# A change to a kernel

A Trainium2 kernel in Tile for eight cores. Each change is traced through the code before it is run; then its result is given, and at the end why.

## The reference

~~~python
import jax, jax.numpy as jnp
from jax import lax
import numpy as np
D_MODEL = 2048
BATCH = 1
SEQ = 256
DEPTH = 2
W_CONV = D_MODEL // 2
HEAD_DIM = 64
N_Q_HEADS = (D_MODEL // 2) // HEAD_DIM
N_KV_HEADS = N_Q_HEADS // 4
GQA_GROUP = N_Q_HEADS // N_KV_HEADS
W_ATT = N_Q_HEADS * HEAD_DIM
W_KV = N_KV_HEADS * HEAD_DIM
W_MIX = W_CONV + W_ATT
IN_SPLITS = [W_CONV, W_CONV, W_CONV, W_ATT, W_KV, W_KV, W_ATT]
W_IN = sum(IN_SPLITS)
CONV_WIDTH = 31
CONV_PAD = CONV_WIDTH // 2
WINDOW = 128
BLK = 128
NUM_BUCKETS = 32
MAX_DISTANCE = 128
PLE_DIM = 256
EPS = 1e-6
NEG = -1e30
kernel_name = "hybrid_conv_swa_parallel_encoder"
def _rmsnorm(x, g):
    xf = x.astype(jnp.float32)
    y = xf * lax.rsqrt(jnp.mean(xf * xf, axis=-1, keepdims=True) + EPS)
    return (y * g.astype(jnp.float32)).astype(x.dtype)
def _layernorm(x, g, b):
    xf = x.astype(jnp.float32)
    mu = jnp.mean(xf, axis=-1, keepdims=True)
    xc = xf - mu
    y = xc * lax.rsqrt(jnp.mean(xc * xc, axis=-1, keepdims=True) + EPS)
    return (y * g.astype(jnp.float32) + b.astype(jnp.float32)).astype(x.dtype)
def _t5_band_buckets():
    q_off = np.arange(BLK)[:, None]
    k_off = np.arange(3 * BLK)[None, :] - BLK
    rel = k_off - q_off
    half = NUM_BUCKETS // 2
    ret = (rel > 0).astype(np.int32) * half
    n = np.abs(rel)
    max_exact = half // 2
    large = max_exact + (np.log(np.maximum(n, 1) / max_exact)
                         / np.log(MAX_DISTANCE / max_exact)
                         * (half - max_exact)).astype(np.int32)
    large = np.minimum(large, half - 1)
    ret = ret + np.where(n < max_exact, n, large)
    return ret.astype(np.int32), (n <= WINDOW)
def _band_bias(rel_bias):
    buckets, band = _t5_band_buckets()
    bias = jnp.take(rel_bias.astype(jnp.float32), jnp.asarray(buckets), axis=0)
    bias = jnp.transpose(bias, (2, 0, 1))
    bias = jnp.where(jnp.asarray(band)[None], bias, NEG)
    return bias.reshape(N_KV_HEADS, GQA_GROUP, BLK, 3 * BLK)
def _window_attention(q, k, v, bias_band, sink):
    B, S = q.shape[0], q.shape[1]
    nb = S // BLK
    scale = HEAD_DIM ** -0.5
    k_pad = jnp.pad(k, ((0, 0), (BLK, BLK), (0, 0), (0, 0)))
    v_pad = jnp.pad(v, ((0, 0), (BLK, BLK), (0, 0), (0, 0)))
    sink_f = sink.astype(jnp.float32).reshape(N_KV_HEADS, GQA_GROUP, 1)
    key_off = jnp.arange(3 * BLK) - BLK
    def one_block(b):
        start = b * BLK
        qb = lax.dynamic_slice_in_dim(q, start, BLK, axis=1)
        kb = lax.dynamic_slice_in_dim(k_pad, start, 3 * BLK, axis=1)
        vb = lax.dynamic_slice_in_dim(v_pad, start, 3 * BLK, axis=1)
        s = jnp.einsum('bqkgd,bskd->bkgqs', qb, kb,
                       preferred_element_type=jnp.float32) * scale + bias_band
        kpos = start + key_off
        valid = (kpos >= 0) & (kpos < S)
        s = jnp.where(valid, s, NEG)
        m = jnp.maximum(jnp.max(s, axis=-1), sink_f)
        e = jnp.exp(s - m[..., None])
        denom = jnp.sum(e, axis=-1) + jnp.exp(sink_f - m)
        pr = (e / denom[..., None]).astype(vb.dtype)
        return jnp.einsum('bkgqs,bskd->bqkgd', pr, vb)
    out = lax.map(one_block, jnp.arange(nb))
    return jnp.moveaxis(out, 0, 1).reshape(B, S, W_ATT)
def _conformer_conv(a_val, a_glu, conv_w, conv_b, cln_g, cln_b):
    a = a_val * jax.nn.sigmoid(a_glu)
    y = lax.conv_general_dilated(
        a, conv_w[:, None, :].astype(a.dtype), window_strides=(1,),
        padding=[(CONV_PAD, CONV_PAD)], dimension_numbers=('NWC', 'WIO', 'NWC'),
        feature_group_count=W_CONV) + conv_b
    y = _layernorm(y, cln_g, cln_b)
    return jax.nn.silu(y)
def setup_float32(seed: int = 0) -> dict:
    key = jax.random.key(0)
    ks = jax.random.split(key, 16)
    f32 = jnp.float32
    nrm = lambda k, shp, s: (jax.random.normal(k, shp, f32) * s)
    return {
        "x": nrm(ks[0], (BATCH, SEQ, D_MODEL), 1.0),
        "p": nrm(ks[1], (DEPTH, BATCH, SEQ, PLE_DIM), 1.0),
        "norm_g": 1.0 + nrm(ks[2], (DEPTH, D_MODEL), 0.02),
        "w_in": nrm(ks[3], (DEPTH, D_MODEL, W_IN), D_MODEL ** -0.5),
        "conv_w": nrm(ks[4], (DEPTH, CONV_WIDTH, W_CONV), CONV_WIDTH ** -0.5),
        "conv_b": nrm(ks[5], (DEPTH, W_CONV), 0.02),
        "cln_g": 1.0 + nrm(ks[6], (DEPTH, W_CONV), 0.02),
        "cln_b": nrm(ks[7], (DEPTH, W_CONV), 0.02),
        "sink": nrm(ks[8], (DEPTH, N_Q_HEADS), 0.5),
        "rel_bias": nrm(ks[9], (NUM_BUCKETS, N_Q_HEADS), 0.5),
        "w_out": nrm(ks[10], (DEPTH, W_MIX, D_MODEL), W_MIX ** -0.5),
        "w_pe": nrm(ks[11], (DEPTH, PLE_DIM, D_MODEL), PLE_DIM ** -0.5),
        "pe_g": 1.0 + nrm(ks[12], (DEPTH, D_MODEL), 0.02),
        "w_pg": nrm(ks[13], (DEPTH, D_MODEL, D_MODEL), D_MODEL ** -0.5),
        "final_g": 1.0 + nrm(ks[14], (D_MODEL,), 0.02),
    }
def reference_float32(x, p, norm_g, w_in, conv_w, conv_b, cln_g, cln_b, sink, rel_bias,
              w_out, w_pe, pe_g, w_pg, final_g):
    B, S, _ = x.shape
    bias_band = _band_bias(rel_bias)
    offs = np.cumsum(IN_SPLITS)[:-1].tolist()
    h = x
    for i in range(DEPTH):
        hn = _rmsnorm(h, norm_g[i])
        u = hn @ w_in[i]
        a_val, a_glu, a_z, q, k, v, b_z = jnp.split(u, offs, axis=-1)
        ya = _conformer_conv(a_val, a_glu, conv_w[i], conv_b[i], cln_g[i], cln_b[i])
        ya = ya * jax.nn.silu(a_z)
        q = q.reshape(B, S, N_KV_HEADS, GQA_GROUP, HEAD_DIM)
        k = k.reshape(B, S, N_KV_HEADS, HEAD_DIM)
        v = v.reshape(B, S, N_KV_HEADS, HEAD_DIM)
        yb = _window_attention(q, k, v, bias_band, sink[i]) * jax.nn.silu(b_z)
        h = h + jnp.concatenate([ya, yb], axis=-1) @ w_out[i]
        e = _rmsnorm(p[i] @ w_pe[i], pe_g[i])
        h = h + e * jax.nn.sigmoid(h @ w_pg[i])
    return _rmsnorm(h, final_g)
_drawn_inputs = setup_float32
def setup_float32(seed=0):
    import zlib
    import numpy as np
    out = dict(_drawn_inputs(seed))
    spreads = {}
    factors = {'norm_g': 6.237,
     'conv_b': 4.911,
     'cln_g': 8.0,
     'cln_b': 8.0,
     'sink': 8.0,
     'pe_g': 23.48,
     'final_g': 7.728}
    for name, (base, spread) in spreads.items():
        noise = np.random.default_rng([zlib.crc32(name.encode()), seed]).standard_normal(out[name].shape)
        drawn = base * np.exp(spread * noise) if base else spread * noise
        out[name] = __import__('jax').numpy.asarray(drawn.astype(out[name].dtype))
    for name, factor in factors.items():
        out[name] = (out[name] * factor).astype(out[name].dtype)
    return out
def setup_inputs():
    return {k: jnp.asarray(v).astype(jnp.bfloat16) for k, v in setup_float32(0).items()}
def reference(**inputs):
    out = reference_float32(**{k: v.astype(jnp.float32) for k, v in inputs.items()})
    return jax.tree.map(lambda v: v.astype(jnp.bfloat16), out)
~~~

## The kernel

This version passes the check below. Parts that the changes do not touch are left out, as marked.

~~~python
import numpy as np
import concourse.bass as bass
from concourse import mybir
from concourse.replica_groups import get_hbm_peer
BF = mybir.dt.bfloat16
F32 = mybir.dt.float32
FH = mybir.dt.float16
ALU = mybir.AluOpType
ACT = mybir.ActivationFunctionType
AX = mybir.AxisListType
ENG = mybir.EngineType
EPS = 1e-6
TAPS = (24, 22)
NEG = -1e30
SEG_OFF = {"val": 0, "glu": 1024, "z": 2048, "q": 3072, "k": 4096, "v": 4352, "bz": 4608}
SLOT = {"glu": 0, "val": 256, "q": 512, "bz": 768, "z": 1024, "k": 1280, "v": 1344}
def input_shard_spec():
    return {}
def _bucket_table():
    rel = np.arange(512) - 255
    half, max_exact = 16, 8
    ret = (rel > 0).astype(np.int32) * half
# ... lines 23 to 32 left out
def kernel(tc, ins, outs):
    with tc.manual_schedule(engines={ENG.PE, ENG.DVE, ENG.Activation, ENG.SP, ENG.Pool}):
        _kernel(tc, ins, outs)
def _kernel(tc, ins, outs):
    nc = tc.nc
    sp = nc.sync
    V, A, P, T = nc.vector, nc.scalar, nc.gpsimd, nc.tensor
    out = outs[0]
    x, p = ins["x"], ins["p"]
    with tc.sbuf_pool(name="sb", bufs=1) as sb, tc.psum_pool(name="ps", bufs=8) as pp, \
            tc.tile_pool(name="dr", bufs=1, space=bass.MemoryType.DRAM) as dr:
        def ps(shape=(128, 512), dtype=F32):
            return pp.tile(list(shape), dtype, name="ps", tag="ps")
        def new(nm, shape, dt=F32, tag=None):
            return sb.tile(list(shape), dt, name=nm, tag=tag or nm)
        pt = new("pt", [128, 4, 256], BF)
        rng = new("rng", [16, 128], BF)
        A.dma_start(out=rng[:], in_=ins["norm_g"][0].rearrange("(k c) -> k c", c=128))
        pid = sp.partition_id()
        par, pair = pid % 2, pid // 2
        acore = A.partition_id()
        aeven = acore % 2
        apar = (1 - aeven) * 256
        xh = new("xh", [128, 2, 1024], BF)
        xsr = new("xsr", [128, 2])
        sp.dma_start(out=xh[:, 0, :], in_=x[0, 0:128, bass.ds(par * 1024, 1024)])
        A.dma_start(out=xh[:, 1, :], in_=x[0, 128:256, bass.ds(aeven * 1024, 1024)])
        L2 = range(2)
        xr1 = [[new(f"xr1_{l}{i}", [128, 256], FH) for i in L2] for l in L2]
        xr2 = [new(f"xr2_{l}", [128, 2, 256], F32) for l in L2]
        xr3 = [new(f"xr3_{l}", [128, 256], FH) for l in L2]
        xr4 = [new(f"xr4_{l}", [128, 256], FH) for l in L2]
        mixA = [[new(f"mixA{l}{t}", [128, 8, 128], FH) for t in L2] for l in L2]
        mixB = [[new(f"mixB{l}{t}", [128, 8, 128], FH) for t in L2] for l in L2]
        hma = [[[new(f"hma{l}{t}{j}", [128, 8, 128], FH) for j in L2] for t in L2] for l in L2]
        he = [new(f"he{t}", [128, 8, 128], FH) for t in L2]
        fin = [[new(f"fin{t}{c}", [128, 8, 128], FH) for c in L2] for t in L2]
        fst = [new(f"fst{t}", [128, 8, 2]) for t in L2]
        hst = new("hst", [128, 8, 2])
        est_all = new("est_all", [128, 8, 4])
        lst_all = [new(f"lsta{l}", [128, 8, 4]) for l in L2]
        shared = [t[:] for t in [xsr] + xr1[0] + xr1[1] + xr2 + xr3 + xr4 + mixB[0] + mixB[1] + mixA[0] + mixA[1] + hma[0][0] + hma[0][1] + hma[1][0] + hma[1][1] + he
                  + fin[0] + fin[1] + fst + [hst, est_all] + lst_all]
        wz = new("wz", [128, 512], BF)
        V.memset(wz[:], 0.0)
        warm = new("warm", [128, 1])
        A.activation(out=warm[:], in_=wz[:, 0:1], func=ACT.Tanh)
        idf = new("idf", [128, 128])
        V.memset(idf[:], 0.0)
        P.affine_select(out=idf[:], in_=idf[:], compare_op=ALU.not_equal, fill=1.0, base=0,
                        pattern=[[-1, 128]], channel_multiplier=1)
        idb = new("idb", [128, 128], BF)
        V.tensor_copy(out=idb[:], in_=idf[:])
        wp = ps()
        for _ in range(9):
            T.matmul(wp[:], lhsT=wz[:, 0:128], rhs=wz[:], start=True, stop=True)
        vpar = V.partition_id() % 2
        chain = []
        def load(out_, in_, depth=None):
            d = sp.dma_start(out=out_, in_=in_)
            if depth and len(chain) >= depth:
                tc.add_manual_dep(d.ins, chain[-depth].ins.name,
                                  mybir.DependencyInfo(mybir.DependencyClass.Sync, mybir.DependencyReason.DATA),
                                  reason="bound the loads queued ahead of an exchange")
            chain.append(d)
        win = [new(f"win{l}", [128, 8, 1408], BF, tag=f"win{l}") for l in L2]
        def load_win(l, seg, parts=1, depth=None, only=None):
            w = 64 if seg in "kv" else 256
            src = ins["w_in"][l].rearrange("(k p) c -> p k c", p=128)
            cs = bass.ds(pair * w + SEG_OFF[seg], w)
            n = 8 // parts
            for i in range(parts) if only is None else [only]:
                if l == 0:
                    s_ = src[:, bass.ds(par * 8 + i * n, n), cs]
                else:
                    s_ = ins["w_in"][l].rearrange("(r j p) c -> p r j c", p=128, j=2)[:, i * n:(i + 1) * n, bass.ds(par, 1), cs]
                    s_ = s_.rearrange("p r j c -> p (r j) c")
                load(win[l][:, i * n:(i + 1) * n, SLOT[seg]:SLOT[seg] + w], s_, depth)
        rcw = new("rcw", [62, 128], BF)
        rows = new("rows", [128, 128], BF)
        V.memset(rows[:], 0.0)
        rb = new("rb", [33, 2], BF)
        V.memset(rb[:], 1.0)
        bt = new("btab", [33, 512], BF)
        bt_d = nc.inline_tensor(_bucket_table(), name="bucket_tab")
        sink = new("sink", [128, 4], BF)
        cs128, cs2 = bass.ds(pid * 128, 128), bass.ds(pid * 2, 2)
        sp.dma_start(out=rcw[:], in_=ins["conv_w"][:, :, cs128].rearrange("l k c -> (l k) c"))
        sp.dma_start(out=rb[0:32, :], in_=ins["rel_bias"][:, cs2])
        P.dma_start(out=bt[:], in_=bt_d[:])
        load_win(0, "glu", 2)
        load_win(0, "val")
        load_win(0, "k")
        load_win(0, "v")
        ppid = P.partition_id()
        pcs128, pcs2 = bass.ds(ppid * 128, 128), bass.ds(ppid * 2, 2)
        for i, nm in enumerate(("conv_b", "cln_g", "cln_b")):
            P.dma_start(out=rows[2 * i:2 * i + 2, :], in_=ins[nm][:, pcs128])
        P.dma_start(out=rows[6:8, :], in_=ins["pe_g"][0].rearrange("(k c) -> k c", c=128)[pcs2, :])
# ... lines 132 to 135 left out
        pegr, fgr = new("pegr", [128, 256], BF), new("fgr", [128, 256], BF)
        cs256 = bass.ds(pid * 256, 256)
        xo = new("xo", [128, 2, 256], BF)
        idh = new("idh", [128, 128], FH)
        V.tensor_copy(out=idh[:], in_=idf[:])
        idb2 = new("idb2", [128, 128], BF)
        V.tensor_scalar(out=idb2[:], in0=idf[:], scalar1=0.5, scalar2=None, op0=ALU.mult)
        onesb = new("onesb", [128, 1], BF)
        V.memset(onesb[:], 1.0)
# ... lines 145 to 152 left out
        V.tensor_copy(out=selK[:, 64:128], in_=idb[:, 0:64])
        V.tensor_copy(out=selV[:], in_=idb[:, 64:128])
        with tc.collective(replica_groups=[list(range(8))], shared_outs=shared, sems=39) as cc:
            sems = list(cc.sems)
            def gather(dst, src, repeat="R p f -> S p R f", rearrange=None):
                s = sems.pop(0)
                inc = cc.remote_dma_broadcast_einops(dst[:], src, remote_sem=s, repeat=repeat if not rearrange else None,
                                                     rearrange=rearrange)
                cc.wait_inc(s, inc, acquire=[dst[:]])
            def swap(dst, src):
                s = sems.pop(0)
                for arm in tc.SwitchCoreId([ENG.Pool], n=128):
                    peer = get_hbm_peer(arm.pa)
                    cc.remote_dma(dst[:], src[:], remote_sem=s, pid=peer.peer_pid, routing_id=peer.peer_routing_id,
                                  dma_engine_mask=peer.peer_dma_mask)
                cc.wait_inc(s, 16, acquire=[dst[:]])
            def rsqrt_cols(nm, ssum, n, scale):
                tmp = new(nm + "_t", [128, n])
                V.tensor_scalar(out=tmp[:], in0=ssum, scalar1=scale, scalar2=EPS, op0=ALU.mult, op1=ALU.add)
                dst = new(nm, [128, n])
                P.tensor_tensor(out=dst[:], in0=tmp[:], in1=mhalf[:, 0:n], op=ALU.pow)
                return dst
            def rowcast(bc, src, ident):
                for i in range(src.shape[1]):
                    T.matmul(bc[:, 128 * i:128 * i + 128], lhsT=src[:, i:i + 1].broadcast_to([128, 128]), rhs=ident[:],
                             start=True, stop=True)
            def split2(nm, src, between=None):
                hi, lo = new(nm + "_hi", [128, 2], BF), new(nm + "_lo", [128, 2], BF)
                V.tensor_copy(out=hi[:], in_=src)
                if between:
                    between()
                V.tensor_tensor(out=lo[:], in0=src, in1=hi[:], op=ALU.subtract)
                return hi, lo
            def rowcast2(bc, terms):
                for i in L2:
                    for term in terms:
                        T.matmul(bc[:, 128 * i:128 * i + 128], lhsT=term[:, i:i + 1].broadcast_to([128, 128]), rhs=idb2[:],
                                 start=term is terms[0], stop=term is terms[1])
            def fill(dst, n):
                for _ in range(n):
                    T.matmul(dst[:], lhsT=wz[:, 0:128], rhs=wz[:, 0:dst.shape[1]], start=True, stop=True)
# ... lines 194 to 199 left out
            def x_stat(t):
                junk = new(f"junk{t}", [128, 1024], BF, tag="junk")
                return A.activation(out=junk[:], in_=xh[:, t, :], func=ACT.Square, accum_out=xss[:, t:t + 1])
# ... lines 203 to 215 left out
            def load_ccw():
                tp = ps((128, 64), BF)
                T.transpose(tp[:, 0:62], rcw[:], idb[0:62, 0:62])
                V.tensor_copy(out=ccw[:], in_=tp[:, 0:62])
                V.tensor_copy(out=ccwf[:], in_=tp[:, 0:62])
            def build_diag(l):
                d = new(f"diag{l}", [128, 31, 128], BF, tag="diag")
                diag.append(d)
                if l == 1:
                    act_taps(1, 0, 15)
                    return
                for a, b in ((0, 8), (8, 16), (16, 24)):
                    diag_taps(0, a, b)
            def act_taps(l, a, b):
                for k in range(a, b):
                    A.activation(out=diag[l][:, k, :], in_=idb[:], func=ACT.Copy, scale=ccwf[:, 31 * l + k:31 * l + k + 1])
            def diag_taps(l, a, b):
                V.tensor_tensor(out=diag[l][:, a:b, :], in0=idb[:].unsqueeze(1).broadcast_to([128, b - a, 128]),
                                in1=ccw[:, 31 * l + a:31 * l + b].unsqueeze(2).broadcast_to([128, b - a, 128]), op=ALU.mult)
# ... lines 235 to 237 left out
            def load_cols():
                tp = ps((128, 128), BF)
                T.transpose(tp[:], rows[:], idb[:])
                V.tensor_copy(out=cols[:], in_=tp[:, 0:16])
# ... lines 242 to 246 left out
            def side_bias():
                for hh in L2:
                    tp = ps()
                    T.matmul(tp[:], lhsT=rb[:, hh:hh + 1].broadcast_to([33, 128]), rhs=bt[:], start=True, stop=True)
                    ts = new(f"ts{hh}", [128, 512], BF)
                    A.copy(out=ts[:], in_=tp[:])
                    td = dr.tile([128, 512], BF, name=f"td{hh}")
                    tds.append((td, ts))
            def side_store(g):
                gated(lambda: [load(td[:], ts[:]) for td, ts in tds], g)
            def side_read():
                for hh in L2:
                    tt = new(f"toep{hh}", [128, 384], BF)
                    d = tds[hh][0][:]
                    sp.dma_start(out=tt[:], in_=bass.AP(tensor=d.tensor, offset=d.offset + 127, ap=[[511, 128], [1, 384]]))
                    toep.append(tt)
            def load_e():
                load(pt[:], p.rearrange("l b (t p) c -> p (l b t) c", p=128))
                load(wpe[:], ins["w_pe"].rearrange("l (k p) c -> p (l k) c", p=128)[:, :, bass.ds(pid * 256, 256)])
            def load_wo(l_, ks):
                load_sq(wout[l_], ins["w_out"][l_], ks)
            def load_wg(l_, ks):
                load_sq(wpg[l_], ins["w_pg"][l_], ks)
            def load_xo():
                load(xo[:], x[0].rearrange("(t p) c -> p t c", p=128)[:, :, bass.ds(pid * 256, 256)])
            def load_tail():
                sp.dma_start(out=pegr[:], in_=ins["pe_g"][1:2, cs256].broadcast_to([128, 256]))
                sp.dma_start(out=fgr[:], in_=ins["final_g"][cs256].unsqueeze(0).broadcast_to([128, 256]))
            wout = [new("wo0", [128, 16, 256], BF)]
            wpg = [new("wg0", [128, 16, 256], BF)]
            def load_sq(dst, src, order, depth=3):
                for k in order:
                    load(dst[:, k:k + 4, :],
                         src.rearrange("(k p) c -> p k c", p=128)[:, k:k + 4, bass.ds(pid * 256, 256)], depth)
            def gated(fn, inst):
                n = len(chain)
                fn()
                tc.add_manual_dep(chain[n].ins, inst.ins.name,
                                  mybir.DependencyInfo(mybir.DependencyClass.Sync, mybir.DependencyReason.DATA),
                                  reason="keep the DMA queues free for exchanges")
            eT = new("eT", [128, 4, 256], F32)
            pT = new("pT", [128, 4, 256], BF, tag="junk")
            eh = new("eh", [128, 4, 256], F32, tag="hT")
            re = new("re", [128, 4])
            esq = new("esq", [128, 4, 256], BF)
            def load_h():
                tp = ps((128, 512), BF)
                for j in L2:
                    for t in L2:
                        T.transpose(tp[:, 256 * j + 128 * t:256 * j + 128 * t + 128], xo[:, t, 128 * j:128 * j + 128], idb[:])
                A.copy(out=h[:].rearrange("p j c -> p (j c)"), in_=tp[:])
            def e_tr(tp, a, b):
                for i in range(a, b):
                    for t in L2:
                        T.transpose(tp[:, 256 * i + 128 * t:256 * i + 128 * t + 128],
                                    pt[:, 2 * (i // 2) + t, 128 * (i % 2):128 * (i % 2) + 128], idb[:])
            est = new("est", [128, 4])
            def e_mm():
                ep = [ps(), ps()]
                for j in L2:
                    for k in L2:
                        T.matmul(ep[0][:, 256 * j:256 * j + 256], lhsT=wpe[:, k, 128 * j:128 * j + 128],
                                 rhs=pT[:, k, :], start=k == 0, stop=k == 1)
                for t in L2:
                    for k in L2:
                        T.matmul(ep[1][:, 256 * t:256 * t + 256], lhsT=pT[:, 2 + k, 128 * t:128 * t + 128],
                                 rhs=wpe[:, 2 + k, :], start=k == 0, stop=k == 1)
                return ep
            def e_out(ep):
                v3 = [e_[:].rearrange("p (j c) -> p j c", j=2) for e_ in ep]
                A.activation(out=esq[:, 0:2, :], in_=v3[0], func=ACT.Square)
                for t in L2:
                    A.activation(out=esq[:, 2 + t, :], in_=ep[1][:, 256 * t:256 * t + 256], func=ACT.Square,
                                 accum_out=est[:, 2 + t:3 + t])
            def e_copy(ep):
                for i, e_ in enumerate(ep):
                    V.tensor_copy(out=eT[:, 2 * i:2 * i + 2, :], in_=e_[:].rearrange("p (j c) -> p j c", j=2))
            def e_stat(estp):
                for t in L2:
                    for j in L2:
                        T.matmul(estp[:, t:t + 1], lhsT=esq[:, j, 128 * t:128 * t + 128],
                                 rhs=onesb[:], start=j == 0, stop=j == 1)
            def e_send(estp):
                g = V.tensor_copy(out=est[:, 0:2], in_=estp)
                gather(est_all, est[:])
                gated(lambda: load_wg(0, (12,)), g)
            def e_rstd(c):
                ess, est_ = new(f"ess{c}", [128, 2]), new(f"est_{c}", [128, 2])
                o = slice(2 * c, 2 * c + 2)
                V.tensor_reduce(out=ess[:], in_=est_all[:, :, o].rearrange("p r f -> p f r"), axis=AX.X, op=ALU.add)
                V.tensor_scalar(out=est_[:], in0=ess[:], scalar1=1.0 / 2048, scalar2=EPS, op0=ALU.mult, op1=ALU.add)
                P.tensor_tensor(out=re[:, o], in0=est_[:], in1=mhalf[:, 0:2], op=ALU.pow)
            pegh = new("pegh", [128, 256])
            def e_scale0(ebc):
                for j in L2:
                    V.scalar_tensor_tensor(out=eh[:, j, :], in0=eT[:, j, :], scalar=cols[:, 6 + j:7 + j],
                                           in1=ebc[:], op0=ALU.mult, op1=ALU.mult)
            def e_scale1():
                V.tensor_scalar(out=pegh[:], in0=pegr[:], scalar1=0.5, scalar2=None, op0=ALU.mult)
                for t in L2:
                    V.scalar_tensor_tensor(out=eh[:, 2 + t, :], in0=eT[:, 2 + t, :], scalar=re[:, 2 + t:3 + t],
                                           in1=pegh[:], op0=ALU.mult, op1=ALU.mult)
            rx = None
            for l in L2:
                def rhs(k, t):
                    if l == 0:
                        return hT[:, k, :]
                    return he[t][:, k, :]
                TS = [None] if l == 0 else [0, 1]
                def part(acc, base, o, t):
                    dst = acc[:, base:base + 256] if t is None else acc[:, base + 128 * t:base + 128 * t + 128]
                    for k in range(8):
                        T.matmul(dst, lhsT=win[l][:, k, o:o + 128], rhs=rhs(k, t), start=k == 0, stop=k == 7)
                def pair_part(acc, s):
                    for t in TS:
                        for c in L2:
                            part(acc, 256 * c, SLOT[s] + 128 * c, t)
                def own(acc):
                    return acc[:, bass.ds(vpar * 256, 256)]
                def theirs(acc):
                    return acc[:, bass.ds(apar, 256)]
                def tile_(nm, dt=F32, w=256, tag=None):
                    return new(nm + str(l), [128, w], dt, tag=tag or nm)
                def msum(nm, acc, recv):
                    s_ = tile_(nm + "m")
                    V.tensor_tensor(out=s_[:], in0=acc, in1=recv, op=ALU.add)
                    return s_
                def mscale(nm, s_, dt=F32, scale=None):
                    o = tile_(nm, dt)
                    if scale is None:
                        V.tensor_tensor(out=o[:], in0=s_[:], in1=rh[:], op=ALU.mult)
                    else:
                        V.scalar_tensor_tensor(out=o[:], in0=s_[:], scalar=scale, in1=rh[:], op0=ALU.mult, op1=ALU.mult)
                    return o
                gl, vl = ps(), ps()
                st1 = [new(f"st1{l}{i}", [128, 256], FH, tag=f"st1{i}") for i in L2]
                st2 = new(f"st2{l}", [128, 2, 256], F32, tag="st2")
                rh = tile_("rh")
                def half_rstd():
                    rbc = ps((128, 256))
                    rowcast2(rbc, split2(f"rx{l}", rx[:, 0:2]))
                    A.copy(out=rh[:], in_=rbc[:])
                if l == 0:
                    side_bias()
                    gated(lambda: load_win(0, "q", 2, None, 0), gate_x)
                    swap(xsr, xss)
                    for k in range(8):
                        for c in L2:
                            T.matmul(gl[:, 256 * c:256 * c + 256], lhsT=win[0][:, k, SLOT["glu"] + 128 * c:SLOT["glu"] + 128 * c + 128],
                                     rhs=hT[:, k, :], start=k + c == 0, stop=k + c == 8)
                    g = A.copy(out=st1[0][:], in_=theirs(gl))
                    swap(xr1[l][0], st1[0])
                    gated(lambda: load_win(0, "q", 2, None, 1), g)
                    act_taps(0, 27, 31)
                    pair_part(vl, "val")
                    xs2 = new("xs2", [128, 2])
                    V.tensor_tensor(out=xs2[:], in0=xss[:], in1=xsr[:], op=ALU.add)
                    rx = rsqrt_cols("rx", xs2[:], 2, 1.0 / 2048)
                    g = A.copy(out=st1[1][:], in_=theirs(vl))
# ... lines 406 to 409 left out
                    kv, qq_ = ps((128, 256)), ps()
                    part(kv, 0, SLOT["k"], None)
                    half_rstd()
                    A.copy(out=st2[:, 0, :], in_=kv[:])
                    for k in range(8):
                        for c in L2:
                            T.matmul(qq_[:, 256 * c:256 * c + 256], lhsT=win[0][:, k, SLOT["q"] + 128 * c:SLOT["q"] + 128 * c + 128],
                                     rhs=hT[:, k, :], start=k + c == 0, stop=k + c == 8)
                else:
                    def by_k(acc, s_, t, ks):
                        for k in ks:
                            for c in L2:
                                o = SLOT[s_] + 128 * c
                                T.matmul(acc[:, 256 * c + 128 * t:256 * c + 128 * t + 128], lhsT=win[1][:, k, o:o + 128],
                                         rhs=he[t][:, k, :], start=k + c + t == 0, stop=k + c + t == 9)
                    by_k(gl, "glu", 0, range(4))
# ... lines 426 to 430 left out
                    hss = new("hss", [128, 2])
                    V.tensor_reduce(out=hss[:], in_=hst[:].rearrange("p r f -> p f r"), axis=AX.X, op=ALU.add)
                    rx = rsqrt_cols("rx1", hss[:], 2, 1.0 / 2048)
                    diag_taps(1, 23, 31)
                    by_k(gl, "glu", 1, range(8))
                    g = A.copy(out=st1[0][:], in_=theirs(gl))
                    swap(xr1[l][0], st1[0])
                    gated(lambda: load_win(1, "q", 2, 3, 1), g)
                    by_k(vl, "val", 1, range(8))
                    g = A.copy(out=st1[1][:], in_=theirs(vl))
# ... lines 441 to 473 left out
                def conv(t, a, b):
                    for k in range(a, b):
                        T.matmul(cps[t][:], lhsT=diag[l][:, k, :],
                                 rhs=apad[:, k + 128 * t:k + 128 * t + 128], start=k == 0, stop=k == 30 and t == 0)
                acc, acc16 = tile_("acc", F32, 128), tile_("acc16", FH, 128)
                def taps(a, b):
                    for k in range(a, b):
                        src, w = apad[:, k + 128:k + 256], ccwf[:, 31 * l + k:31 * l + k + 1]
                        if k == TAPS[l]:
                            V.tensor_scalar(out=acc[:], in0=src, scalar1=w, scalar2=None, op0=ALU.mult)
                        else:
                            V.scalar_tensor_tensor(out=(acc16 if k == 30 else acc)[:], in0=src, scalar=w, in1=acc[:],
                                                   op0=ALU.mult, op1=ALU.add)
                y16, ysq = tile_("y16", FH), tile_("ysq", BF)
                lp = ps((128, 16))
                def y_stats(t):
                    o = slice(128 * t, 128 * t + 128)
                    A.activation(out=y16[:, o], in_=cps[t][:], func=ACT.Identity, bias=cb)
                    A.activation(out=ysq[:, o], in_=cps[t][:], func=ACT.Square, bias=cb)
                def y_mm(t):
                    o = slice(128 * t, 128 * t + 128)
                    T.matmul(lp[:, t:t + 1], lhsT=y16[:, o], rhs=onesk[:], start=True, stop=True)
                    T.matmul(lp[:, 2 + t:3 + t], lhsT=ysq[:, o], rhs=onesk[:], start=True, stop=True)
# ... lines 497 to 516 left out
                conv(1, 12, TAPS[l])
                T.matmul(cps[1][:], lhsT=idh[:], rhs=acc16[:], start=False, stop=True)
                y_stats(1)
                sc = [ps(), ps()]
                def scores(hh):
                    for qq in L2:
                        o = sc[hh][:, 256 * qq:256 * qq + 256]
                        T.matmul(o, lhsT=qb_[64 * hh:64 * hh + 64, 128 * qq:128 * qq + 128],
                                 rhs=(kz if hh else kvb)[64 * hh:64 * hh + 64, :], start=True, stop=True)
                e = new(f"e{l}", [128, 4, 256], FH, tag="e")
                den, nm, es = tile_("den", F32, 4), tile_("nm", F32, 4), tile_("es", F32, 4)
                mx, ns = tile_("mx", F32, 4), tile_("ns", F32, 4)
                sb_ = new(f"sb{l}", [128, 4, 256], F32, tag="scb")
                def rowmax(hh, between=None):
                    for qq in L2:
                        i = 2 * hh + qq
                        V.tensor_tensor_reduce(out=sb_[:, i, :], in0=sc[hh][:, 256 * qq:256 * qq + 256],
                                               in1=toep[hh][:, 128 * (1 - qq):128 * (1 - qq) + 256], scale=1.0,
                                               scalar=sinkf[:, 2 * l + hh:2 * l + hh + 1], op0=ALU.add, op1=ALU.max,
                                               accum_out=mx[:, i:i + 1])
                    if between:
                        between()
                    V.tensor_scalar(out=nm[:, 2 * hh:2 * hh + 2], in0=mx[:, 2 * hh:2 * hh + 2], scalar1=-1.0, scalar2=None,
                                    op0=ALU.mult)
                    V.tensor_scalar(out=ns[:, 2 * hh:2 * hh + 2], in0=mx[:, 2 * hh:2 * hh + 2], scalar1=-1.0,
                                    scalar2=sinkf[:, 2 * l + hh:2 * l + hh + 1], op0=ALU.mult, op1=ALU.add)
                def exps(hh):
                    for qq in L2:
                        i = 2 * hh + qq
                        A.activation(out=e[:, i, :], in_=sb_[:, i, :], func=ACT.Exp,
                                     bias=nm[:, i:i + 1], accum_out=den[:, i:i + 1])
                    if hh:
                        A.activation(out=es[:], in_=ns[:], func=ACT.Exp)
                def send_half(nm_, acc, dst):
                    st = tile_(nm_, FH)
                    g = A.copy(out=st[:], in_=theirs(acc))
                    swap(dst, st)
                    return g
# ... lines 555 to 558 left out
                y_mm(1)
                lst = tile_("lst", F32, 4)
                gate_lst = V.tensor_copy(out=lst[:], in_=lp[:, 0:4])
                gather(lst_all[l], lst[:])
                rowmax(0)
                if l == 0:
                    gated(lambda: load_wo(0, (4, 8, 12)), gate_lst)
                    e_tr(ptp, 2, 4)
                    A.copy(out=pT[:].rearrange("p i c -> p (i c)"), in_=ptp[:])
                else:
                    gated(lambda: (load_wo(1, (12,)), load_wg(1, (0,))), gate_lst)
                scores(1)
                pair_part(zl, "z")
                exps(0)
                ls, rm = tile_("ls", F32, 4), tile_("rm", FH, 4)
                m2, var, var2 = tile_("m2", F32, 2), tile_("var", F32, 2), tile_("var2", F32, 2)
                V.tensor_reduce(out=ls[:], in_=lst_all[l][:].rearrange("p r f -> p f r"), axis=AX.X, op=ALU.add)
                V.tensor_tensor(out=m2[:], in0=ls[:, 0:2], in1=ls[:, 0:2], op=ALU.mult)
                V.tensor_tensor(out=var[:], in0=ls[:, 2:4], in1=m2[:], op=ALU.subtract)
                V.tensor_scalar(out=var2[:], in0=var[:], scalar1=0.0, scalar2=EPS, op0=ALU.max, op1=ALU.add)
                P.tensor_tensor(out=rm[:, 0:2], in0=var2[:], in1=mhalf[:, 0:2], op=ALU.pow)
                g3 = send_half("st3", zl, xr3[l])
                gated(lambda: load_wg(1, (4, 8)) if l else (load_xo(), load_wg(0, (0, 4))), g3)
                rowmax(1, lambda: V.tensor_tensor(out=rm[:, 2:4], in0=ls[:, 0:2], in1=rm[:, 0:2], op=ALU.mult))
                exps(1)
                bl, lbc = ps(), ps()
                bzp = [(c, t) for t in TS for c in L2]
                bzm = [(c, t, k) for c, t in bzp for k in range(8)]
                for i, (c, t, k) in enumerate(bzm):
                    if i == (8 if l else 4):
                        rowcast(lbc, rm, idh)
                    o, w = SLOT["bz"] + 128 * c, 256 if t is None else 128
                    T.matmul(bl[:, 256 * c + 128 * (t or 0):256 * c + 128 * (t or 0) + w], lhsT=win[l][:, k, o:o + 128],
                             rhs=rhs(k, t), start=k == 0, stop=k == 7)
                t1, t2, th, uh = tile_("t1", tag="ghm"), tile_("t2", FH, tag="vhm"), tile_("lnt", FH, tag="gt"), tile_("uh", FH, tag="gh")
                uz, ya, yb = tile_("uz", FH, tag="vh"), tile_("ya", FH), tile_("yb", FH)
                hg, hb = halfg[:, l:l + 1], halfg[:, 2 + l:3 + l]
                prT = new(f"prT{l}", [128, 2, 512], FH, tag="prT")
                tpe = ps((128, 1024), FH)
                for kb in L2:
                    for i in range(4):
                        T.transpose(tpe[:, 512 * kb + 128 * i:512 * kb + 128 * i + 128], e[:, i, 128 * kb:128 * kb + 128], idh[:])
                V.tensor_tensor(out=t1[:], in0=y16[:], in1=lbc[:, 0:256], op=ALU.mult)
                V.tensor_tensor(out=t2[:], in0=t1[:], in1=lbc[:, 256:512], op=ALU.subtract)
                zhm = msum("zh", own(zl), xr3[l][:])
                V.tensor_scalar(out=uh[:], in0=t2[:], scalar1=hg, scalar2=hb, op0=ALU.mult, op1=ALU.add)
                g4 = send_half("st4", bl, xr4[l])
                if l == 0:
                    gated(lambda: load_wg(0, (8,)), g4)
                A.activation(out=th[:], in_=uh[:], func=ACT.Tanh)
                dt_, rc4 = tile_("dt", F32, 4), tile_("rc4", FH, 4)
                V.tensor_tensor(out=dt_[:], in0=den[:], in1=es[:], op=ALU.add)
                zh = mscale("zh", zhm, FH)
                zt = tile_("zt", FH)
                A.activation(out=zt[:], in_=zh[:], func=ACT.Tanh)
                A.copy(out=prT[:, 0, :], in_=tpe[:, 0:512])
                A.copy(out=prT[:, 1, :], in_=tpe[:, 512:1024])
                with nc.allow_low_precision(reason="operand of an fp16 product"):
                    V.reciprocal(out=rc4[:], in_=dt_[:])
                V.tensor_tensor(out=uz[:], in0=uh[:], in1=zh[:], op=ALU.mult)
                ua = tile_("ua", FH)
                V.scalar_tensor_tensor(out=ua[:], in0=th[:], scalar=1.0, in1=uz[:], op0=ALU.add, op1=ALU.mult)
                bhm = msum("bh", own(bl), xr4[l][:])
                def ya_out(t):
                    o = slice(128 * t, 128 * t + 128)
                    V.scalar_tensor_tensor(out=ya[:, o], in0=zt[:, o], scalar=1.0, in1=ua[:, o], op0=ALU.add, op1=ALU.mult)
                    gather(mixA[l][t], ya[:, o])
                ya_out(0)
                bh = mscale("bh", bhm, FH)
                bth = tile_("bt", FH)
                A.activation(out=bth[:], in_=bh[:], func=ACT.Tanh)
                ya_out(1)
                pv, recb = ps((128, 256)), ps((128, 256))
                for hh in L2:
                    for qq in L2:
                        i = 2 * hh + qq
                        T.matmul(recb[64 * hh:64 * hh + 64, 128 * qq:128 * qq + 128],
                                 lhsT=rc4[:, i:i + 1].broadcast_to([128, 64]), rhs=idh[:], start=True, stop=True)
                if l == 0:
                    ep = e_mm()
                else:
                    fill(pv, 4)
                for hh in L2:
                    for kb in L2:
                        T.matmul(pv[64 * hh:64 * hh + 64, :], lhsT=vz[:, 64 * kb:64 * kb + 64],
                                 rhs=prT[:, kb, 256 * hh:256 * hh + 256], start=kb == 0, stop=kb == 1)
                bhr, pb = tile_("bhr", FH, tag="bhm"), tile_("pb", FH)
                V.tensor_tensor(out=bhr[:], in0=bh[:], in1=recb[:], op=ALU.mult)
                V.tensor_tensor(out=pb[:], in0=pv[:], in1=bhr[:], op=ALU.mult)
                for t in L2:
                    o = slice(128 * t, 128 * t + 128)
                    gy = V.scalar_tensor_tensor(out=yb[:, o], in0=bth[:, o], scalar=1.0, in1=pb[:, o], op0=ALU.add, op1=ALU.mult)
                    gather(mixB[l][t], yb[:, o])
                if l:
                    gated(lambda: load_wg(1, (12,)), gy)
                    e_scale1()
                if l == 0:
                    e_out(ep)
                    load_h()
                    build_diag(1)
                wo = [[ps((128, 128)) for j in L2] for t in L2]
                hm16 = [[new(f"hm16{l}{t}{j}", [128, 128], FH, tag=f"hm16{t}{j}") for j in L2] for t in L2]
                hme = [new(f"hme{l}{t}", [128, 2, 128], F32, tag=f"hme{t}") for t in L2]
                fill(wo[0][0], 6 if l else 8)
                def wo_mm(half, t, j):
                    for k in range(8):
                        T.matmul(wo[t][j][:], lhsT=wout[l][:, 8 * half + k, 128 * j:128 * j + 128],
                                 rhs=(mixB if half else mixA)[l][t][:, k, :], start=half + k == 0, stop=half + k == 8)
                for half, t, j in ((0, 0, 0), (0, 0, 1), (0, 1, 0), (1, 0, 0), (1, 0, 1), (0, 1, 1), (1, 1, 0), (1, 1, 1)):
                    wo_mm(half, t, j)
                    if l == 0 and (half, t, j) == (0, 0, 0):
                        estp = ps((128, 2))
                        e_stat(estp[:])
                        e_send(estp[:])
                        e_copy(ep)
                    if half:
                        o = slice(128 * t, 128 * t + 128)
                        last = V.tensor_tensor(out=hm16[t][j][:], in0=wo[t][j][:], in1=h[:, j, o], op=ALU.add)
                        gather(hma[l][t][j], hm16[t][j][:])
                        if l == 0 and (t, j) == (0, 0):
                            e_rstd(0)
                if l == 0:
                    gated(lambda: (load_win(1, "glu", 2, 3), load_win(1, "val", 2, 3, 0)), last)
                    def hme_out(t, j):
                        V.tensor_tensor(out=hme[t][:, j, :], in0=wo[t][j][:], in1=h[:, j, 128 * t:128 * t + 128], op=ALU.add)
                    re_terms = split2("re", re[:, 0:2], lambda: hme_out(0, 0))
                    for t, j in ((0, 1), (1, 0), (1, 1)):
                        hme_out(t, j)
                sqs = [new(f"sq{l}{t}", [128, 2, 128], BF, tag=f"sq{t}") for t in L2]
                stp = ps((128, 2))
                def stat_mm(t):
                    for j in L2:
                        T.matmul(stp[:, t:t + 1], lhsT=sqs[t][:, j, :], rhs=onesb[:], start=j == 0, stop=j == 1)
                def stat1(t):
                    stat_mm(t)
                    if t == 1:
                        hs = new("hs", [128, 2])
                        V.tensor_copy(out=hs[:], in_=stp[:])
                        gather(hst, hs[:])
                def gate(t, done):
                    o = slice(128 * t, 128 * t + 128)
                    wgs = [ps((128, 128)), ps((128, 128))]
                    th = new(f"gth{l}{t}", [128, 2, 128], F32, tag=f"gth0{t}")
                    ge = new(f"ge{l}{t}", [128, 2, 128], F32, tag=f"ge0{t}")
                    for j in L2:
                        for r in range(8):
                            T.matmul(wgs[j][:], lhsT=wpg[l][:, 2 * r, 128 * j:128 * j + 128], rhs=hma[l][t][0][:, r, :],
                                     start=r == 0, stop=False)
                    if t == 0:
                        ebc = ps((128, 256))
# ... lines 709 to 715 left out
                    def mul_e(j):
                        V.scalar_tensor_tensor(out=ge[:, j, :], in0=th[:, j, :], scalar=1.0, in1=eh[:, j, o], op0=ALU.add,
                                               op1=ALU.mult)
                    def add_h(j):
                        V.tensor_tensor(out=h[:, j, o], in0=ge[:, j, :], in1=hme[t][:, j, :], op=ALU.add)
# ... lines 721 to 754 left out
                def residual():
                    for t in L2:
                        tp = ps((128, 256), FH)
                        for j in L2:
                            T.transpose(tp[:, 128 * j:128 * j + 128], hm16[t][j][:], idh[:])
                        V.tensor_tensor(out=hme[t][:].rearrange("p j c -> p (j c)"), in0=tp[:], in1=eh[:, 2 + t, :], op=ALU.add)
                def finish_r(t):
                    fsc, tmp, rf = new(f"fsc{t}", [128, 16]), new(f"rft{t}", [128, 1]), new(f"rf{t}", [128, 1])
                    V.tensor_scalar(out=fsc[:], in0=fst[t][:].rearrange("p r f -> p (r f)"), scalar1=1.0 / 2048, scalar2=EPS,
                                    op0=ALU.mult, op1=ALU.add, accum_out=tmp[:])
                    yield
                    P.tensor_tensor(out=rf[:], in0=tmp[:], in1=mhalf[:, 0:1], op=ALU.pow)
                    rfs.append(rf)
                    yield
                def finish_o(t, a, c):
                    o = slice(1024 * a, 1024 * a + 1024)
                    dst = ots[t][:, o].rearrange("p (r j f) -> p r j f", r=4, j=2)[:, :, c, :]
                    src = fin[t][c][:, 4 * a:4 * a + 4, :]
                    if a and (t == 0 or c == 0):
                        A.activation(out=dst, in_=src, func=ACT.Copy, scale=rfs[t][:, 0:1])
                    else:
                        V.tensor_scalar(out=dst, in0=src, scalar1=rfs[t][:, 0:1], scalar2=None, op0=ALU.mult)
                    if c:
                        (A if a else sp).dma_start(out=out[0, 128 * t:128 * t + 128, o], in_=ots[t][:, o])
                def finish(t):
                    for a, c in ((0, 0), (1, 0), (0, 1), (1, 1)):
                        finish_o(t, a, c)
                def gate_mm(t, jin, wgs, c):
                    for r in range(8):
                        T.matmul(wgs[c][:], lhsT=hma[l][t][jin][:, r, :], rhs=wpg[l][:, 2 * r + jin, 128 * c:128 * c + 128],
                                 start=r + jin == 0, stop=r + jin == 8)
# ... lines 786 to 794 left out
                    def mul_e(o):
                        V.tensor_tensor(out=ge[t][:, o], in0=gth[t][:, o], in1=eh[:, 2 + t, o], op=ALU.mult)
                    def add_h(c, o):
                        V.tensor_tensor(out=ht[t][:, o], in0=ge[t][:, o], in1=hme[t][:, c, :], op=ALU.add)
                    def scale_g(o):
                        V.tensor_tensor(out=fbs[t][:, o], in0=ht[t][:, o], in1=fgr[:, o], op=ALU.mult)
# ... lines 801 to 822 left out
~~~

## The check

Each version is built for the chip and then run in the instruction-level simulator with its race detector on. The run must end, and the outputs must be finite and agree with the reference within bounds. A version can fail by a data race, a semaphore race, a deadlock, NaN or inf, wrong values, a read of memory that it has not written, or a refusal by the build. The simulator fills memory that was never written with NaN and refuses most reads of bytes that still belong to an earlier tile. Tile gives a tile its slot at its first write; tiles of one tag take their slots in the order in which the code first writes them, while other ready work may be reordered; a deadlock over slots is found when the kernel is built.

## Change 1, to the kernel above

~~~diff
--- before.py
+++ after.py
@@ -87,6 +87,7 @@
         for _ in range(9):
             T.matmul(wp[:], lhsT=wz[:, 0:128], rhs=wz[:], start=True, stop=True)
         vpar = V.partition_id() % 2
+        tpar = T.partition_id() % 2
         chain = []
         def load(out_, in_, depth=None):
             d = sp.dma_start(out=out_, in_=in_)
@@ -301,12 +302,13 @@
                         T.transpose(tp[:, 256 * i + 128 * t:256 * i + 128 * t + 128],
                                     pt[:, 2 * (i // 2) + t, 128 * (i % 2):128 * (i % 2) + 128], idb[:])
             est = new("est", [128, 4])
-            def e_mm():
+            def e_mm(between):
                 ep = [ps(), ps()]
                 for j in L2:
                     for k in L2:
                         T.matmul(ep[0][:, 256 * j:256 * j + 256], lhsT=wpe[:, k, 128 * j:128 * j + 128],
                                  rhs=pT[:, k, :], start=k == 0, stop=k == 1)
+                between()
                 for t in L2:
                     for k in L2:
                         T.matmul(ep[1][:, 256 * t:256 * t + 256], lhsT=pT[:, 2 + k, 128 * t:128 * t + 128],
@@ -358,11 +360,16 @@
                     for k in range(8):
                         T.matmul(dst, lhsT=win[l][:, k, o:o + 128], rhs=rhs(k, t), start=k == 0, stop=k == 7)
                 def pair_part(acc, s):
-                    for t in TS:
-                        for c in L2:
-                            part(acc, 256 * c, SLOT[s] + 128 * c, t)
+                    cts = [(c, t, k) for t in TS for c in L2 for k in range(8)]
+                    for i, (c, t, k) in enumerate(cts):
+                        o, w, b = SLOT[s] + 128 * c, 256 if t is None else 128, 256 * c + 128 * (t or 0)
+                        T.matmul(acc[:, b:b + w], lhsT=win[l][:, k, o:o + 128], rhs=rhs(k, t), start=i == 0,
+                                 stop=i == len(cts) - 1)
                 def own(acc):
                     return acc[:, bass.ds(vpar * 256, 256)]
+                def add_theirs(acc, recv):
+                    T.matmul(acc[:, bass.ds(tpar * 256, 256)], lhsT=idh[:], rhs=recv[:], start=False, stop=True,
+                             skip_group_check=True)
                 def theirs(acc):
                     return acc[:, bass.ds(apar, 256)]
                 def tile_(nm, dt=F32, w=256, tag=None):
@@ -587,9 +594,11 @@
                 for i, (c, t, k) in enumerate(bzm):
                     if i == (8 if l else 4):
                         rowcast(lbc, rm, idh)
+                    if i == (16 if l else 10):
+                        add_theirs(zl, xr3[l])
                     o, w = SLOT["bz"] + 128 * c, 256 if t is None else 128
                     T.matmul(bl[:, 256 * c + 128 * (t or 0):256 * c + 128 * (t or 0) + w], lhsT=win[l][:, k, o:o + 128],
-                             rhs=rhs(k, t), start=k == 0, stop=k == 7)
+                             rhs=rhs(k, t), start=i == 0, stop=i == len(bzm) - 1)
                 t1, t2, th, uh = tile_("t1", tag="ghm"), tile_("t2", FH, tag="vhm"), tile_("lnt", FH, tag="gt"), tile_("uh", FH, tag="gh")
                 uz, ya, yb = tile_("uz", FH, tag="vh"), tile_("ya", FH), tile_("yb", FH)
                 hg, hb = halfg[:, l:l + 1], halfg[:, 2 + l:3 + l]
@@ -598,17 +607,17 @@
                 for kb in L2:
                     for i in range(4):
                         T.transpose(tpe[:, 512 * kb + 128 * i:512 * kb + 128 * i + 128], e[:, i, 128 * kb:128 * kb + 128], idh[:])
+                dt_, rc4 = tile_("dt", F32, 4), tile_("rc4", FH, 4)
                 V.tensor_tensor(out=t1[:], in0=y16[:], in1=lbc[:, 0:256], op=ALU.mult)
                 V.tensor_tensor(out=t2[:], in0=t1[:], in1=lbc[:, 256:512], op=ALU.subtract)
-                zhm = msum("zh", own(zl), xr3[l][:])
+                V.tensor_tensor(out=dt_[:], in0=den[:], in1=es[:], op=ALU.add)
                 V.tensor_scalar(out=uh[:], in0=t2[:], scalar1=hg, scalar2=hb, op0=ALU.mult, op1=ALU.add)
+                A.activation(out=th[:], in_=uh[:], func=ACT.Tanh)
                 g4 = send_half("st4", bl, xr4[l])
                 if l == 0:
                     gated(lambda: load_wg(0, (8,)), g4)
-                A.activation(out=th[:], in_=uh[:], func=ACT.Tanh)
-                dt_, rc4 = tile_("dt", F32, 4), tile_("rc4", FH, 4)
-                V.tensor_tensor(out=dt_[:], in0=den[:], in1=es[:], op=ALU.add)
-                zh = mscale("zh", zhm, FH)
+                zh = tile_("zh", FH)
+                V.tensor_tensor(out=zh[:], in0=own(zl), in1=rh[:], op=ALU.mult)
                 zt = tile_("zt", FH)
                 A.activation(out=zt[:], in_=zh[:], func=ACT.Tanh)
                 A.copy(out=prT[:, 0, :], in_=tpe[:, 0:512])
@@ -618,15 +627,11 @@
                 V.tensor_tensor(out=uz[:], in0=uh[:], in1=zh[:], op=ALU.mult)
                 ua = tile_("ua", FH)
                 V.scalar_tensor_tensor(out=ua[:], in0=th[:], scalar=1.0, in1=uz[:], op0=ALU.add, op1=ALU.mult)
-                bhm = msum("bh", own(bl), xr4[l][:])
                 def ya_out(t):
                     o = slice(128 * t, 128 * t + 128)
                     V.scalar_tensor_tensor(out=ya[:, o], in0=zt[:, o], scalar=1.0, in1=ua[:, o], op0=ALU.add, op1=ALU.mult)
                     gather(mixA[l][t], ya[:, o])
                 ya_out(0)
-                bh = mscale("bh", bhm, FH)
-                bth = tile_("bt", FH)
-                A.activation(out=bth[:], in_=bh[:], func=ACT.Tanh)
                 ya_out(1)
                 pv, recb = ps((128, 256)), ps((128, 256))
                 for hh in L2:
@@ -635,9 +640,13 @@
                         T.matmul(recb[64 * hh:64 * hh + 64, 128 * qq:128 * qq + 128],
                                  lhsT=rc4[:, i:i + 1].broadcast_to([128, 64]), rhs=idh[:], start=True, stop=True)
                 if l == 0:
-                    ep = e_mm()
+                    ep = e_mm(lambda: add_theirs(bl, xr4[l]))
                 else:
                     fill(pv, 4)
+                    add_theirs(bl, xr4[l])
+                bh, bth = tile_("bh", FH), tile_("bt", FH)
+                V.tensor_tensor(out=bh[:], in0=own(bl), in1=rh[:], op=ALU.mult)
+                A.activation(out=bth[:], in_=bh[:], func=ACT.Tanh)
                 for hh in L2:
                     for kb in L2:
                         T.matmul(pv[64 * hh:64 * hh + 64, :], lhsT=vz[:, 64 * kb:64 * kb + 64],
~~~

### Trace

1. The hunks in order.
- `tpar = T.partition_id() % 2`: a parity value on PE.
- `e_mm(between)`: a callback between the two halves of `ep`.
- `pair_part`: one `start` and one `stop` for the whole bank. New `add_theirs`: an identity matmul of `recv` onto a parity-selected half of `acc`, without `start`.
- bz loop: `add_theirs(zl, xr3[l])` at i 10 or 16; `bl` gets one `start` and one `stop`.
- After the transposes: `dt_` and the `th` Tanh move earlier; `zhm` goes; `zh` reads `own(zl)` from PSUM.
- `bhm`, `bh` and `bth` leave the `ya_out` area.
- `add_theirs(bl, xr4[l])` inside `e_mm` or after `fill(pv, 4)`; then `bh` from `own(bl)`, then `bth`.

2. `tpar`. Does PE select the half that V later reads? `own` uses `vpar * 256` and `add_theirs` uses `tpar * 256`, both `partition_id() % 2` of the same core. On an even core both give columns 0:256, on an odd core 256:512. What arrives is the peer's `theirs(acc)`, with `apar = (1 - aeven) * 256`: an odd peer sends 0:256, which is the even core's own half. The halves match. A range of 256 fp32 from offset 0 or 256 stays in one 2 KiB bank.

3. `pair_part`, l = 0, `TS = [None]`. 16 trips: i=0 is c=0, k=0, columns 0:256, `start` true; i=7 is c=0, k=7; i=8 is c=1, k=0, columns 256:512, `start` false; i=15 has `stop`. Does i=8 add to stale data? By the Trainium skill's PSUM page, a `first_mm` matmul clears the bits of the whole bank on the quadrants it writes (all four here), and a matmul without it overwrites where the bit is clear. Columns 256:512 have not been written since i=0, so i=8 overwrites. `vl` also goes through this path, with the same result.
For l = 1: 32 trips, order t, c, k. i=0 writes 0:128, i=8 writes 256:384, i=16 (t=1, c=0) writes 128:256, i=24 writes 384:512. Each of those column groups is clear at its first write and added to for seven more trips. Sums are right.

4. Would a group check object to column groups without their own `start` and `stop`? The printed glu loop already uses `start=k + c == 0, stop=k + c == 8` over two column halves of one bank, exactly this shape, and that code passes the check. For `add_theirs`, which comes after the `stop`, the line carries `skip_group_check=True`.

5. Does `add_theirs` add or overwrite? For `zl` the bits of all 512 columns are set after `pair_part`, and no later `start` goes into that bank before i=10 or 16: the intervening PE writes go to `bl` and `lbc`, which are separate `ps()` tiles of a full bank each. So the matmul adds.
For `bl` the old `start=k == 0` would have cleared c=0's bits when c=1 began, and then `add_theirs` on an even core would have overwritten. The diff replaces it with `start=i == 0`. l=0: `bzm` has 16 entries, (0,None,0..7) then (1,None,0..7); only i=0 clears. l=1: `bzp` is (0,0),(1,0),(0,1),(1,1), 32 trips, distinct columns 0:128, 256:384, 128:256, 384:512. All bits are set at i=15 or 31, and `add_theirs(bl)` follows on PE. `fill(pv, 4)` and the first half of `e_mm` start other banks. The value adds.

6. Operands: `idh` is fp16 [128,128], `xr3[l]` and `xr4[l]` are fp16 [128,256], output fp32 [128,256] in PSUM: K=128, N=256, under 512. `idh.T @ recv` is `recv`, since `idh` is a cast of `idf`. The operands match in dtype, and multiplying by 1.0 and 0.0 into fp32 keeps each value unless the receive buffer holds a non-finite element. Is `recv` filled? `swap` ends with `cc.wait_inc(s, 16, acquire=[dst[:]])`, so a PE read after it is a tracked read of that acquired tile, as PE already reads gathered `mixA` and `hma`.

7. Is the PE write into `zl` ordered after A's read of the other half? `send_half("st3", zl, xr3[l])` performs `A.copy(out=st[:], in_=theirs(acc))` on that bank earlier in program order. Arrival of `xr3` from the peer does not prove that this core's copy has ended, so another edge is needed. Tile's dependency tracking serializes any two engines' accesses to one bank within a tensor, so the later matmul waits for the copy. V's `zh` read of `own(zl)` follows the matmul the same way. The same holds for `bl`: copy in `send_half("st4", ...)`, then matmul, then V's `bh`. No unordered bank pair remains.

8. Can PE waiting on an exchange close a cycle? At i=10 (l=0) PE waits for `xr3`. Its chain: `zl` complete on PE before the loop, A's copy on each core, then Pool's swap. A's earlier instruction `exps(0)` needs `rowmax(0)` and `scores(0)`, all issued before. Pool's `pow` into `rm` precedes the swap and needs the `lst_all` gather, which needs `y_mm(1)`, also earlier on PE. Nothing there needs `bl`.
At `add_theirs(bl)`, PE waits for `xr4`: A's copy now sits behind `th`, `th` behind `uh`, behind `t2` and `dt_` on V; those need `lbc` (rowcast at i=4 or 8), `y16`, `den` and `es`. `es` is from `exps(1)`, which needs `scores(1)` and `rowmax(1)`, earlier than the bz loop. Every source precedes the waiting matmul.
V's `bh` comes after `ya_out(1)`, whose `zt`, `ua` need `zl` done at the earlier point. `recb` needs `rc4`, issued by V before. `pv` follows on PE and V's `bhr` after. The chain goes forward only.

9. PSUM slots: `zl` and `bl` live longer. First-write order from `zl`: zl 0, bl 1, lbc 2, tpe 3, recb 4, ep0 5, ep1 6, pv 7, wo00 8, wo01 9. `bl`'s last reader is V's `bh`, which needs only matmuls before `pv`. `ep1` at 6 and `pv` at 7 need the slots of tiles ahead of `zl`, untouched by the change. With l=1, the two `ep` tiles are missing: wo00 6, wo01 7, wo10 8, wo11 9, again after `bh` can run. No tile that PE must write before `add_theirs(bl)` waits on `bl`.

10. SBUF tags: `zhm` and `bhm` as fp32 tiles vanish; `bhr` still takes tag `bhm`, now as its only user. `bh`, `bt`, `zh` keep their tags and dtypes. `th` with tag `gt` moves on A only past the `st4` copy, which does not touch that tag. `dt_` moves to after `exps(1)` wrote `den` and `es`, and before `V.reciprocal`.

11. Values: before, (own + recv) * `rh`; now PSUM holds own + recv and V multiplies by `rh`. V takes one PSUM input and one SBUF input per instruction, within the one-PSUM-input rule. The callback: `e_mm(lambda: ...)` at its one printed call; it runs once, at l=0.

12. Weighing. The riskiest access is the register-offset accumulate `acc[:, bass.ds(tpar * 256, 256)]` with `start=False`; it is closed by the single `start=i == 0` in both `pair_part` and the bz loop. The Trainium skill does not say whether PE output takes a register-held offset; V and A read PSUM through one here, so some doubt remains there about the build. No printed line gives a fault, and a pass is expected.

Verdict before the run: it passes the check (chance of passing: 83 in 100).

### Result

The version passed the check.

## Why change 1 passed

A near version gave wrong values:

~~~text
AssertionError: relative error 7.787354e-01 > 2e-2
assert 0.7787354454007522 < 0.02
~~~

From that version to this one:

~~~diff
--- before.py
+++ after.py
@@ -361,7 +361,9 @@
                         T.matmul(dst, lhsT=win[l][:, k, o:o + 128], rhs=rhs(k, t), start=k == 0, stop=k == 7)
                 def pair_part(acc, s):
-                    for t in TS:
-                        for c in L2:
-                            part(acc, 256 * c, SLOT[s] + 128 * c, t)
+                    cts = [(c, t, k) for t in TS for c in L2 for k in range(8)]
+                    for i, (c, t, k) in enumerate(cts):
+                        o, w, b = SLOT[s] + 128 * c, 256 if t is None else 128, 256 * c + 128 * (t or 0)
+                        T.matmul(acc[:, b:b + w], lhsT=win[l][:, k, o:o + 128], rhs=rhs(k, t), start=i == 0,
+                                 stop=i == len(cts) - 1)
                 def own(acc):
                     return acc[:, bass.ds(vpar * 256, 256)]
@@ -597,5 +599,5 @@
                     o, w = SLOT["bz"] + 128 * c, 256 if t is None else 128
                     T.matmul(bl[:, 256 * c + 128 * (t or 0):256 * c + 128 * (t or 0) + w], lhsT=win[l][:, k, o:o + 128],
-                             rhs=rhs(k, t), start=k == 0, stop=k == 7)
+                             rhs=rhs(k, t), start=i == 0, stop=i == len(bzm) - 1)
                 t1, t2, th, uh = tile_("t1", tag="ghm"), tile_("t2", FH, tag="vhm"), tile_("lnt", FH, tag="gt"), tile_("uh", FH, tag="gh")
                 uz, ya, yb = tile_("uz", FH, tag="vh"), tile_("ya", FH), tile_("yb", FH)
@@ -611,8 +613,8 @@
                 V.tensor_tensor(out=dt_[:], in0=den[:], in1=es[:], op=ALU.add)
                 V.tensor_scalar(out=uh[:], in0=t2[:], scalar1=hg, scalar2=hb, op0=ALU.mult, op1=ALU.add)
+                A.activation(out=th[:], in_=uh[:], func=ACT.Tanh)
                 g4 = send_half("st4", bl, xr4[l])
                 if l == 0:
                     gated(lambda: load_wg(0, (8,)), g4)
-                A.activation(out=th[:], in_=uh[:], func=ACT.Tanh)
                 zh = tile_("zh", FH)
                 V.tensor_tensor(out=zh[:], in0=own(zl), in1=rh[:], op=ALU.mult)
~~~

The riskiest point is `add_theirs`: it writes with `start=False` into a half that earlier matmuls filled, and it must add. The Trainium skill's PSUM page gives the rule: a `first_mm` write clears the has_written bits (not the data) of its whole 2 KiB bank on the quadrants it writes, here all four, and a later matmul without it overwrites wherever a bit is clear. Here `start=i == 0`, in `pair_part` and in the bz loop, makes one clear per bank. Every column's bit is set again by the time `add_theirs` runs, so the peer's partial is added.

The near version has `start=k == 0` per column group. At l = 0 the c=1 start clears the bits of columns 0:256, so on even cores `add_theirs` replaces their own partial with the peer's. At l = 1 the fourth start leaves bits set only in 384:512, so even cores lose all 256 own columns and odd cores lose 256:384. `zh` and `bh` are then finite but incomplete, matching "relative error 7.787354e-01".

The third differing hunk only moves the Tanh. The kernel before the change used the same repeated starts safely, because clearing leaves data in place and `msum` added the received half on V.

The trace in hindsight. Step 5 decided it: bits are set everywhere before `add_theirs`, and the old `start=k == 0` would have cleared the c=0 half. Step 3 gives the same for `pair_part`.

Step 9 is false for l = 0: "wo00 8, wo01 9". `load_h()` writes its own `ps` tile before `wo`, and `estp` is written after the first `wo_mm`, so the order is load_h's tile 8, wo00 9, estp 10, wo01 11. wo00's fill still follows `add_theirs(bl)`, and `bh` needs only matmuls before `pv`, so the conclusion stands.

The pass settles step 12's doubt for the build and simulator: a PE output at a register-held offset is accepted. No run on a chip is shown.

To carry over. When a matmul with `start=False` is added onto a PSUM bank that several column groups filled, list every `start` issued in that bank beforehand: any start on the same quadrants after a group's last write makes the new matmul overwrite that group's columns.
